# A change to a kernel

A Trainium2 kernel in raw Bass. Each change is traced through the code before it is run; then its result is given, and at the end why.

## The inputs

From the reference program:

~~~python
D_MODEL = 1024
BATCH = 1
SEQ = 256
DEPTH = 1
MIX_WIDTH = D_MODEL
SGU_GROUPS = 4
SGU_CH = D_MODEL // 8
SGU_WIDTH = SGU_GROUPS * SGU_CH
CHUNK = 128
DIFF_HEADS = 4
DIFF_QK_DIM = D_MODEL // 16
DIFF_V_DIM = 2 * DIFF_QK_DIM
DIFF_QK_WIDTH = DIFF_HEADS * 2 * DIFF_QK_DIM
DIFF_WIDTH = DIFF_HEADS * DIFF_V_DIM
Q_BLOCK = 128
IN_WIDTH = 2 * SGU_WIDTH + 2 * DIFF_QK_WIDTH + DIFF_WIDTH
MEM_LEN = 256
MEM_HEADS = 4
MEM_HEAD_DIM = D_MODEL // MEM_HEADS
MEM_WIDTH = MEM_HEADS * MEM_HEAD_DIM
N_GROUPS = 4
EXPERTS_PER_GROUP = 8
N_EXPERTS = N_GROUPS * EXPERTS_PER_GROUP
TOP_K = 2
D_EXPERT = D_MODEL // 2
EXPERT_BLOCK = 128
RMS_EPS = 1e-6
LN_EPS = 1e-5
DEPTH_2 = 2
N_A_LAYERS = (DEPTH_2 + 1) // 2
N_B_LAYERS = DEPTH_2 - N_A_LAYERS
HEAD_DIM = 64
MEM_WIDTH_2 = MEM_HEADS * HEAD_DIM
PRIMARY_WIDTH = D_MODEL - MEM_WIDTH_2
B_HEADS = PRIMARY_WIDTH // HEAD_DIM
CONV_CH = PRIMARY_WIDTH
CONV_WIDTH = 31
D_FF = 256 * ((8 * D_MODEL // 3 + 255) // 256)
MOBA_BLOCK = 256
def setup_inputs(seed=0):
    out = dict(first_inputs(seed))
    for name, value in second_inputs(seed + 1).items():
        if name != "x":
            out[name + "_2"] = value
    return out
def setup_inputs(seed=0):
    import zlib
    import numpy as np
    out = dict(_drawn_inputs(seed))
    spreads = {}
    factors = {'sgu_ln_b': 4.055,
     'lambda_k1': 4.47,
     'lambda_q2': 4.519,
     'norm_xq': 2.751,
     'norm_mem': 3.775,
     'b_router_group': 18.62,
     'b_router_expert': 7.278,
     'ffn1_norm_g_2': 8.0,
     'mix_norm_g_2': 8.0,
     'mem_norm_g_2': 8.0,
     'mem_q_norm_g_2': 8.0,
     'mem_k_norm_g_2': 8.0,
     'ffn2_norm_g_2': 8.0,
     'a_dw_bias_2': 33.752,
     'a_ln_g_2': 64.0,
     'a_ln_b_2': 64.0,
     'kv_norm_g_2': 36.081,
     'k_norm_g_2': 33.023,
     'b_q_norm_g_2': 40.185}
    for name, (base, spread) in spreads.items():
        noise = np.random.default_rng([zlib.crc32(name.encode()), seed]).standard_normal(out[name].shape)
        drawn = base * np.exp(spread * noise) if base else spread * noise
        out[name] = __import__('jax').numpy.asarray(drawn.astype(out[name].dtype))
    for name, factor in factors.items():
        out[name] = (out[name] * factor).astype(out[name].dtype)
    return out
~~~

## The kernel

This version passes the check below. Parts that the changes do not touch are left out, as marked.

~~~python
from contextlib import ExitStack
import concourse.bass as bass
import numpy as np
from concourse import mybir
P = 128
F32 = mybir.dt.float32
F32R = mybir.dt.float32r
BF16 = mybir.dt.bfloat16
I32 = mybir.dt.int32
U32 = mybir.dt.uint32
ALU = mybir.AluOpType
ACT = mybir.ActivationFunctionType
AX = mybir.AxisListType.X
TOK = 256
TT = TOK // P
D = 1024
KT = D // P
CW = 256
# ... lines 19 to 21 left out
D_FF = 2816
PAIRS = D_FF // CW
# ... lines 24 to 26 left out
EG = 4
# ... lines 28 to 33 left out
CAUSAL_W = 384
C_ID, C_ONES, C_BLK, C_ROT, C_LT, C_TRIL, C_ND, C_CAUSAL, C_SLOT, C_GRP, C_THR, C_FREQ, C_END = (
# ... lines 36 to 42 left out
    for half in (0, 64):
# ... lines 44 to 57 left out
    for half in (0, 64):
        c[half:half + 16, C_FREQ] = np.tile(freq, 2)
    return c
G_MIX, G_XQ, G_MEM, G_FFN1, G_MIX2, G_MEM2, G_FFN2, G_KV, G_LNG, G_LNB, G_DWB, G_SGUB, G_A = (
    0, 8, 16, 24, 40, 56, 72, 88, 96, 102, 108, 114, 118)
CONV_TAPS, CONV_TILES = 31, 6
TAP_GROUPS = [(j, 4) for j in range(0, CONV_TAPS, 4)]
PE_TAPS = 12
TAP_GROUPS += [(j, 2) for j in range(0, PE_TAPS, 4)]
DW_ROWS = CONV_TAPS * CONV_TILES
G_DW, G_HEAD = 128, 128 + DW_ROWS
# ... lines 69 to 107 left out
def build(nc, ins, consts, out):
# ... lines 109 to 112 left out
    ffn_starts = [starts[f"ffn{i}"] for i in range(4)]
    in_ffn = {c for s in ffn_starts for c in range(s, s + 3 * PAIRS)}
    with ExitStack() as ctx:
# ... lines 116 to 119 left out
        ps = [ctx.enter_context(nc.psum_tensor(f"bank{i}", [P, 512], F32)) for i in range(8)]
# ... lines 121 to 142 left out
        cst = sb("cst", [P, C_END])
# ... lines 144 to 156 left out
        before = cst[:, C_LT:C_LT + P]
# ... lines 158 to 202 left out
        nmax, psum_e, rsum = take(8), take(8), take(8)
# ... lines 204 to 214 left out
        half_rstd, kv_rstd, kv_sq, query_sq = take(2), take(2), take(2), take(2)
# ... lines 216 to 231 left out
        chunk_used = sem("chunk_used")
        evac_a, evac_v = sem("evac_a"), sem("evac_v")
        ss_ready, ms_ready, rt_ready, xn_ready = [sem(n) for n in ("ss_ready", "ms_ready", "rt_ready", "xn_ready")]
        tr_done, xhi_ready, xlo_ready = sem("tr_done"), sem("xhi_ready"), sem("xlo_ready")
        s_full, nm_ready, e_ready, p_ready, t_done, pt_ready, o_done, o_hi, o_evac = [sem(n) for n in (
# ... lines 237 to 245 left out
        h_ready = sem("h_ready")
        outer_half = sem("outer_half")
# ... lines 248 to 251 left out
        ffn_half, h_tile = sem("ffn_half"), sem("h_tile")
# ... lines 253 to 270 left out
        moe_done, out_done = sem("moe_done"), sem("out_done")
# ... lines 272 to 279 left out
        last_mix = starts["ffn2"] + 3 * PAIRS
        act_evac = set(range(0, 4)) | set(range(22, 26)) | set(range(last_mix, last_mix + 10))
        evac_count, seen = {}, {"a": 0, "v": 0}
        for c in linear:
            e = "a" if c in act_evac else "v"
            seen[e] += 1
# ... lines 286 to 291 stand in the diff
            a, col, kind = plan[c]
            if kind == "cols":
# ... lines 294 to 311 left out
        def prob_slot(u):
            if u >= 8 and u % 4 < 2:
                return xn[:, 0, 512 * (u % 4):512 * (u % 4) + 512]
            return prob[:, u % 2, :]
        def gate_sums(q):
            return FT * q if q < 1 else FT * (2 * q - 1)
        def stat_cols(u, tt=None):
            s = 2 * (u % 2 if u < 8 else u % 4)
            return slice(s, s + 2) if tt is None else slice(s + tt, s + tt + 1)
        def slot_free(u):
            return u // 2 if u < 8 else max(4, u - 7)
# ... lines 323 to 339 left out
        def _(sp):
# ... lines 341 to 352 left out
            def load_expert(x, parity, slot, sem_):
                a = ins[("w_gate", "w_up", "w_down")[slot // 2]][0].rearrange("e (p k) n -> p e (k n)", p=P)
                dst = expert_pair(parity, slot).rearrange("p (o s) n -> p o (s n)", o=1)
# ... lines 356 to 367 left out
            for slot in range(2 * SPLIT):
                sp.wait_ge(chunk_used, max(range(slot % SPLIT, moe_at, SPLIT)) + 1)
                if slot in PAIR_SECOND:
                    load_expert(1, 1, slot - 1, alt_in[slot - 1])
            sp.wait_ge(r_done, 1)
            sp.dma_start(mem2_w[:, :, :], ins["w_mem_kv_2"][1].rearrange("(k p) n -> p k n", p=P)).then_inc(in_m2r, 16)
# ... lines 374 to 376 left out
            sp.wait_ge(main["y_full"], 2 * EXPERTS - 2)
            for half, slot in enumerate(MEM2_SLOT):
                src = ins["w_mem_kv_2"][0].rearrange("(k p) n -> p k n", p=P)[:, :, CW * half:CW * half + CW]
                sp.dma_start(raw[:, slot, :].rearrange("p (k n) -> p k n", k=KT), src).then_inc(in_m2w[half], 16)
            for c in range(moe_at, moe_at + 4):
                load_chunk(c)
            sp.wait_ge(main["y_full"], 2 * EXPERTS)
            sp.wait_ge(extra_ready, 1)
            extra = sp.value_load(extra_i[0:1, 0:1], min_val=0, max_val=MAX_ROUNDS - 1)
            with sp.If(extra > 0):
                with sp.Fori(0, extra) as r:
                    with sp.Fori(0, EXPERTS) as x:
                        sp.wait_ge(over["spread"], EXPERTS * r + x + 1)
                        for slot in (0, 2, 4):
                            load_expert(x, 1, slot, over_in)
            for i in range(2):
                sp.wait_ge(m2_kv, 1 + i)
                load_chunk(moe_at + 4 + i)
            c = moe_at + RAW
            while c < n_chunks:
                if c - RAW in ffn_starts:
                    s = c - RAW
                    gate, up, down = (plan[s + j][0] for j in range(3))
                    with sp.Fori(1, PAIRS // 2) as i:
                        for j in range(RAW):
                            sp.wait_ge(lo_ready, s + 6 * i + (j - RAW + 1))
# ... lines 403 to 406 left out
                                src = down.rearrange("(k p) n -> p k n", p=P)[:, bass.ds(4 * i + 2 * half, 2), :]
                            sp.dma_start(chunk_slot(s + j, "cols" if j % 3 < 2 else "rows"), src).then_inc(raw_in[(s + j) % RAW], 16)
# ... lines 409 to 417 stand in the diff
            pool.dma_start(rows_b, taps[0:P]).then_inc(in_taps, 16)
            pool.dma_start(rows_c[0:DW_ROWS - P, :], taps[P:DW_ROWS]).then_inc(in_taps, 16)
# ... lines 420 to 437 left out
            pool.wait_ge(h_ready, 1)
# ... lines 439 to 442 left out
            pool.wait_ge(s_full, 12)
            pool.dma_start(mem2_a, ins["mem_2"][0].rearrange("(t p) d -> p t d", p=P)).then_inc(in_mem2, 16)
            pool.wait_ge(hlo_ready, 2)
            for g, (j0, tile) in enumerate(TAP_GROUPS):
# ... lines 447 to 449 left out
                for t in range(2):
                    first = G_DW + 6 * j0 + tile + t
                    dst = diag[:, 8 * (g % 2):8 * (g % 2) + 8, :].rearrange("p (j t) c -> p j t c", t=2)[:, 0:taps_n, t, :]
                    ins_ = pool.tensor_tensor(dst, ident.unsqueeze(1).broadcast_to([P, taps_n, P]),
                                              cols[:, first:first + 6 * (taps_n - 1) + 1:6].unsqueeze(2).broadcast_to([P, taps_n, P]),
# ... lines 455 to 457 left out
        def _(pe):
            n = {"turn": 0, "fresh": 0, "unit": 0, "head": 0, "out": 0, "hs": 0, "rot": 0}
            def split_product(dst, a_hi, a_lo, b_hi, b_lo, first, last):
                pe.matmul(dst, a_hi, b_hi, start=first, stop=False, skip_group_check=True)
                pe.matmul(dst, a_lo, b_hi, start=False, stop=False, skip_group_check=True)
# ... lines 463 to 481 stand in the diff
                for i in range(ahead):
                    tiles(i, 1).then_inc(tr_done, 1)
                for i in range(ahead, fills):
                    pe.wait_ge(xlo_ready, first + i - 1)
                    tiles(i, 0)
                    tiles(i, 1).then_inc(tr_done, 1)
                n["turn"] += fills
# ... lines 489 to 494 left out
            def linear_rows(c, x, fresh=False):
# ... lines 496 to 504 left out
                mm.then_inc(chunk_used, 1)
            def linear_cols(c, x, fresh=False):
# ... lines 507 to 515 left out
                mm.then_inc(chunk_used, 1)
            def start_linear(c):
                pe.wait_ge(lo_ready, c + 1)
                at = linear.index(c)
                if at >= 4:
                    e, count = evac_count[linear[at - 4]]
                    pe.wait_ge(evac_a if e == "a" else evac_v, count)
            def x_ready():
                pe.wait_ge(xlo_ready, n["turn"])
            def start_outer(c0):
                pe.wait_ge(lo_ready, c0 + 1)
                at = linear.index(c0)
                for c in linear[at - 4:at]:
                    e, count = evac_count[c]
                    pe.wait_ge(evac_a if e == "a" else evac_v, count)
            def linear_outer(c0, i, kp, x, tiles_ready=None, tts=range(TT)):
# ... lines 532 to 536 left out
                for j in range(2):
                    k = 2 * kp + j
                    if tiles_ready is not None:
                        pe.wait_ge(tiles_ready, k + 1)
                    for tt in tts:
                        for half in range(2):
# ... lines 543 to 550 stand in the diff
                u = n["unit"]
                if u >= 2:
                    pe.wait_ge(e_ready, u - 1)
                for cols_, pairs in parts:
                    for i, (q, k) in enumerate(pairs):
                        mm = pe.matmul(ps[4 + u % 2][:, cols_], q, k, start=i == 0, stop=i == len(pairs) - 1,
                                       skip_group_check=True)
                mm.then_inc(s_full, 1)
# ... lines 559 to 561 left out
            def turn_probs(p, blocks):
# ... lines 563 to 568 left out
                mm.then_inc(t_done, 1)
# ... lines 570 to 868 left out
            def attend(heads, beside=None):
                first, unit = n["head"], n["unit"]
# ... lines 871 to 881 left out
            def tap_group(g):
                j0, tile = TAP_GROUPS[g]
                last = min(CONV_TAPS if tile == 4 else PE_TAPS, CONV_TAPS) - 1
                pe.wait_ge(diag_ready, g + 1)
                for j in range(j0, min(j0 + 4, CONV_TAPS)):
                    for t in range(2):
# ... lines 888 to 894 stand in the diff
                        pe.matmul(ps[bank][:, :], zeros[:, 0:P], zeros[:, :], start=True, stop=False, skip_group_check=True)
                def gate_or_up(slot, j, bank, fresh):
# ... lines 897 to 905 left out
                def pair(i, phase, last, first=False):
                    cb = s + 3 * i
                    keys = last and before_last is not None
# ... lines 909 to 914 stand in the diff
                    gate_or_up(up, 0, ps[6], False).then_inc(up0_done, 1)
                    if first:
# ... lines 917 to 921 left out
                    gate_or_up(gate, 1, ps[5], False).then_inc(chunk_used, 1)
# ... lines 923 to 926 left out
                    gate_or_up(up, 1, ps[7], False).then_inc(chunk_used, 1)
# ... lines 928 to 934 left out
                    for j in range(2):
                        pe.wait_ge(hlo_ready, 2 * i + (b + j + 1))
                        for tt in range(TT):
                            for half in range(2):
# ... lines 939 to 946 stand in the diff
                if q >= 1:
                    pair(0, s % SPLIT, False, True)
                with pe.Fori(int(q >= 1), PAIRS - 1) as i:
                    pair(i, s % SPLIT, False)
                if before_last is not None:
                    before_last()
                pair(PAIRS - 1, s % SPLIT, True)
# ... lines 954 to 976 left out
            pe.wait_ge(evac_v, evac_count[c0 + 5][1])
# ... lines 978 to 984 left out
            pe.wait_ge(evac_v, evac_count[c0 + 6][1])
            pe.matmul(tap_bank[2][:, :], zeros[:, 0:P], zeros[:, :], start=True, stop=False, skip_group_check=True)
            attend([memory_head(0, head) for head in range(4)], taps_beside)
            for i, (sem_, count) in enumerate(((tap_done, 2 * CONV_TAPS), (conv_ready, 1), (conv_ready, 2))):
# ... lines 989 to 999 left out
            linear_outer(c0 + 7, 0, 3, 1, tts=(1,))
# ... lines 1001 to 1014 stand in the diff
                pe.wait_ge(sq_ready, hs + i + 1)
                for tt in range(TT):
# ... lines 1017 to 1021 left out
            def rotated(i):
                pe.wait_ge(evac_a, evac_count[c0 + i][1])
# ... lines 1024 to 1046 left out
            def beside_heads(step):
# ... lines 1048 to 1050 left out
                if step == 2:
                    linear_rows(c0 + 8, 1)
                    pe.wait_ge(hn_ready, hs + 1)
                    pe.wait_ge(evac_a, evac_count[c0 + 7][1])
# ... lines 1055 to 1058 left out
                if step == 6:
                    pe.wait_ge(evac_a, evac_count[c0 + 8][1])
# ... lines 1061 to 1064 left out
            pe.wait_ge(o_evac, n["out"])
            start_outer(c0 + 10)
# ... lines 1067 to 1073 stand in the diff
            n = {"warm": 0, "chunk": 0, "norm": 0, "turn": 0, "unit": 0, "head": 0, "ohi": 0, "hs": 0}
            def round_chunk(c):
                act.wait_ge(raw_in[c % RAW], landed(c))
                if c >= SPLIT:
                    act.wait_ge(chunk_used, c - SPLIT + 1)
# ... lines 1079 to 1086 left out
            def row_stats(src, ready=None):
                i = n["norm"]
                warm(ACT.Sqrt)
                if n["turn"]:
                    act.wait_ge(tr_done, n["turn"])
                for tt in range(TT):
                    if ready is not None:
                        act.wait_ge(*ready[tt])
                    act.activation(xn[:, tt, :], src[:, tt, :], ACT.Square,
                                   accum_out=sumsq[:, tt:tt + 1]).then_inc(ss_ready, 1)
                act.wait_ge(ms_ready, i + 1)
                act.activation(root, meansq, ACT.Sqrt).then_inc(rt_ready, 1)
                n["norm"] += 1
            def unscaled_stats(ready, x, gain):
                i = n["norm"]
                warm(ACT.Sqrt)
                act.wait_ge(*ready[0])
                act.activation(xn[:, 0, :], h[:, 0, :], ACT.Square, accum_out=sumsq[:, 0:1]).then_inc(ss_ready, 1)
                split_turned(x, gain)
                act.wait_ge(*ready[1])
                act.activation(xn[:, 1, :], h[:, 1, :], ACT.Square, accum_out=sumsq[:, 1:2]).then_inc(ss_ready, 1)
                act.wait_ge(ms_ready, i + 1)
                act.activation(root, meansq, ACT.Sqrt).then_inc(rt_ready, 1)
                n["norm"] += 1
# ... lines 1111 to 1120 left out
            def exps(width, src, scale, in_bank):
                u = n["unit"]
                act.wait_ge(nm_ready, u + 1)
                if in_bank:
                    act.wait_ge(t_done, slot_free(u))
                if width == CAUSAL_W:
                    parts = (slice(0, P), slice(P, CAUSAL_W))
                else:
                    parts = (slice(0, TOK), slice(TOK, 2 * TOK))
                for tt, cols_ in enumerate(parts):
                    ins_ = act.activation(prob_slot(u)[:, cols_], src[:, cols_], ACT.Exp, scale=scale,
                                          bias=nmax[:, stat_cols(u, tt)], accum_out=psum_e[:, stat_cols(u, tt)])
                ins_.then_inc(e_ready, 1)
                n["unit"] += 1
# ... lines 1135 to 1171 left out
            for c in range(10):
                round_to(c + 3)
                if c < 4:
                    used(c)
                    dst = (u_a if c < 2 else v_a)[:, :, (c % 2) * CW:(c % 2) * CW + CW]
# ... lines 1177 to 1195 left out
                    exps(CAUSAL_W, prob[:, n["unit"] % 2, :], 2.0 ** (-8.0 * (hd + 1) / 4), False)
# ... lines 1197 to 1254 left out
            for tt in range(TT):
                ins_ = act.activation(prob_t[:, 0, 4 * tt:4 * tt + 4], glog[:, 8 * tt:8 * tt + 4], ACT.Exp,
                                      bias=gneg[:, tt:tt + 1], accum_out=gsum[:, tt:tt + 1])
# ... lines 1258 to 1318 left out
            def swiglu(q, before_last=None, beside_first=None):
                s = ffn_starts[q]
                warm(ACT.Silu)
                round_to(s + 3)
                if beside_first is not None:
                    beside_first()
                if q >= 1:
                    act.wait_ge(row_made, q)
                    act.activation(scale_row, ps[7][:, 0:TOK], ACT.Copy).then_inc(row_ready, 1)
                sums = 1 if q < 1 else 2
                def gate_and_up(i):
                    for j in range(2):
                        if j == 0:
                            act.wait_ge(gate0_done, i + (PAIRS * q + 1))
                        else:
                            act.wait_ge(chunk_used, 3 * i + (s + 1))
                        act.activation(f_silu[:, j, :], ps[4 + j][:, TOK:2 * TOK], ACT.Copy).then_inc(gate_part, 1)
                        act.wait_ge(gsum_ready, 2 * sums * i + (gate_sums(q) + sums * (j + 1)))
                        act.activation(f_silu[:, j, :], f_silu[:, j, :], ACT.Silu).then_inc(silu_ready, 1)
                        if j == 0:
                            act.wait_ge(up0_done, i + (PAIRS * q + 1))
                        else:
                            act.wait_ge(chunk_used, 3 * i + (s + 2))
                        act.activation(f_prod[:, j, :], ps[6 + j][:, TOK:2 * TOK], ACT.Copy).then_inc(up_part, 1)
                with act.Fori(0, PAIRS // 2) as it:
                    for half in range(2):
                        gate_and_up(2 * it + half)
                        for j in range(3):
                            c0_ = s + 3 * half + 3 + j
                            act.wait_ge(raw_in[c0_ % RAW], 16 * it + landed(c0_))
                            act.wait_ge(chunk_used, 6 * it + (c0_ - SPLIT + 1))
                            act.activation(whi[:, c0_ % SPLIT, :], raw[:, c0_ % RAW, :], ACT.Copy).then_inc(hi_ready, 1)
                n["chunk"] = s + 3 * PAIRS
                if before_last is not None:
                    before_last()
                gate_and_up(PAIRS - 1)
                round_to(s + 3 * PAIRS + 2)
# ... lines 1356 to 1362 left out
            row_stats(h, ((h_tile, 1), (h_ready, 3)))
            mem2_out()
            split_turned(1, G_FFN1)
# ... lines 1366 to 1372 stand in the diff
                round_to(c0 + 2 * i + 4)
                used(c0 + 2 * i + 1)
# ... lines 1375 to 1380 left out
            def attend(widths, x, tiles, beside=None):
                first = n["head"]
                warm(ACT.Exp)
# ... lines 1384 to 1390 stand in the diff
                        beside(s)
                    if 2 <= s < len(widths) + 2:
                        copy_probs(widths[s - 2])
                    if s >= 5 and s % 2:
                        out_hi(x, tiles[(s - 5) // 2], 1, first + s - 3)
# ... lines 1396 to 1405 left out
            for ct in range(CONV_TILES + 1):
                if ct < CONV_TILES:
                    act.wait_ge(cn_ready, ct + 1)
                    act.activation(conv_sq[:, ct, :], conv_out[:, ct, :], ACT.Silu, scale=cols[:, G_LNG + ct:G_LNG + ct + 1],
                                   bias=cols[:, G_LNB + ct:G_LNB + ct + 1]).then_inc(csilu_ready, 1)
                if ct >= 1:
                    act.wait_ge(csilu_ready, ct)
                    act.activation(xhi[1][:, ct - 1, :], conv_sq[:, ct - 1, :], ACT.Copy).then_inc(chi_ready, 1)
# ... lines 1414 to 1422 stand in the diff
                used(c0 + i)
# ... lines 1424 to 1426 left out
                act.activation(dst, bank_rows(c0 + i), ACT.Copy,
# ... lines 1428 to 1463 left out
        def _(dve):
            n = {"chunk": 0, "norm": 0, "turn": 0, "unit": 0, "head": 0, "out": 0, "hs": 0, "rot": 0, "link": 0, "outer": 0}
            def link(ins_):
                n["link"] += 1
                ins_.then_inc(v_link, 1)
                dve.wait_ge(v_link, n["link"])
# ... lines 1470 to 1473 left out
            def split_to(c):
                while n["chunk"] < min(c, n_chunks) and not (n["chunk"] == moe_at and not n.get("moe")):
                    split_chunk(n["chunk"])
                    n["chunk"] += 1
            def row_scale():
                i = n["norm"]
                dve.wait_ge(ss_ready, 2 * i + 2)
                dve.tensor_scalar(meansq, sumsq, 1.0 / D, RMS_EPS, ALU.mult, ALU.add).then_inc(ms_ready, 1)
# ... lines 1482 to 1492 left out
            def split_turned(x, gain, kps=range(KT // 2)):
                for kp in kps:
# ... lines 1495 to 1505 left out
                    n["turn"] += 1
            def bank_rows(c):
                return linear_bank(c)[:, :].rearrange("p (t n) -> p t n", t=2)
            def used(c):
                dve.wait_ge(chunk_used, c + 1)
            def copy_out(c, dst):
                used(c)
                dve.tensor_copy(dst, bank_rows(c)).then_inc(evac_v, 1)
# ... lines 1514 to 1522 stand in the diff
                dve.wait_ge(evac_v, evac_count[c0 + 3][1])
                dve.tensor_copy(bn2[:, 0:1], rstd[:, 0:1]).then_inc(h_ready, 1)
            def causal_max(bias, mult, slope):
                u = n["unit"]
                slot, nm = prob_slot(u), nmax[:, stat_cols(u)]
                dve.wait_ge(s_full, u + 1)
                if slot_free(u):
                    dve.wait_ge(t_done, slot_free(u))
# ... lines 1531 to 1540 stand in the diff
                u = n["unit"]
                dve.wait_ge(s_full, u + 1)
                nm = nmax[:, stat_cols(u)]
                link(dve.tensor_reduce(nm, ps[4 + u % 2][:, :].rearrange("p (t n) -> p t n", t=2), AX, ALU.max, negate=True))
                dve.tensor_scalar(nm, nm, scale, None, ALU.mult).then_inc(nm_ready, 1)
                n["unit"] += 1
# ... lines 1547 to 1568 left out
            def out_lo(x, k0, tiles, head):
                dve.wait_ge(o_hi, n["olo"] + 1)
                dve.tensor_tensor(xlo[x][:, k0:k0 + tiles, :], out_bank(head)[:, 0:tiles * TOK].rearrange("p (a b) -> p a b", a=tiles),
                                  xhi[x][:, k0:k0 + tiles, :].bitcast(F32), ALU.subtract).then_inc(o_evac, 1)
# ... lines 1573 to 1654 left out
            for hd in range(4):
                slope = 2.0 ** (-8.0 * (hd + 1) / 4)
# ... lines 1657 to 1832 left out
            def expert_group(g, last):
                dve.wait_ge(main["sel"], g + 1)
                for tt in range(TT):
                    one = sel[:, tt, :].rearrange("p (e s) -> p e s", e=EG)
                    share = wgt[:, tt, bass.ds(g * EG, EG)].unsqueeze(2).broadcast_to([P, EG, SLOTS])
                    for rep in range(4):
                        dst = selw[:, tt, :].rearrange("p (e r s) -> p e r s", e=EG, r=4)[:, :, rep, :]
# ... lines 1840 to 1878 left out
            for tt in range(TT):
                for half in range(2):
                    dst = h[:, tt, half * 512:half * 512 + 512]
# ... lines 1882 to 1887 left out
            for tt in range(TT):
                ins_ = dve.scalar_tensor_tensor(h[:, tt, :], h[:, tt, :], rstd[:, tt:tt + 1], gain_b, ALU.mult, ALU.mult)
                ins_.then_inc(h_tile if tt == 0 else h_ready, 1)
            dve.wait_ge(h_ready, 3)
            def swiglu(q, beside_first=None):
# ... lines 1893 to 1898 left out
                def gate_sum(i, j):
                    dve.wait_ge(gate_part, 2 * i + (b + j + 1))
                    dve.tensor_tensor(f_silu[:, j, :], f_silu[:, j, :], ps[4 + j][:, 0:TOK], ALU.add).then_inc(gsum_ready, 1)
# ... lines 1902 to 1904 left out
                def hidden_tile(i, j):
                    dve.wait_ge(up_part, 2 * i + (b + j + 1))
                    dve.tensor_tensor(f_prod[:, j, :], f_prod[:, j, :], ps[6 + j][:, 0:TOK], ALU.add).then_inc(usum_ready, 1)
# ... lines 1908 to 1926 left out
                                              whi[:, c0_ % SPLIT, :].bitcast(F32), ALU.subtract).then_inc(lo_ready, 1)
                n["chunk"] = s + 3 * PAIRS
# ... lines 1929 to 1944 stand in the diff
            for layer in range(2):
                rows_ = k2_t[layer]
                link(dve.tensor_tensor(prob[:, layer, :].rearrange("p (t n) -> p t n", t=2), rows_, rows_, ALU.mult))
                ins_ = dve.tensor_reduce(kss[:, 8 * layer:8 * layer + 8], prob[:, layer, :].rearrange("p (g d) -> p g d", d=64),
                                         AX, ALU.add)
            link(ins_)
            dve.tensor_scalar(kms, kss, 1.0 / 64, RMS_EPS, ALU.mult, ALU.add).then_inc(m2_ms, 1)
            split_to(moe_at + 2)
# ... lines 1953 to 1980 left out
            for i in range(3):
# ... lines 1982 to 1989 left out
                dve.tensor_copy(bn2[:, 0:1], rstd[:, 0:1]).then_inc(evac_v, 1)
                dve.tensor_copy(bn2[:, 2:3], rstd[:, 0:1]).then_inc(evac_v, 1)
            split_to(c0 + 9)
            tap(8)
            head_norm(c0 + 6, qm_t[0], HG_MQ)
            def attend(widths, x, tiles, beside=None):
                unit, head = n["unit"], n["unit"] - 4
# ... lines 1997 to 2003 stand in the diff
                        probs(unit + s - 1, widths[s - 1])
                    if s >= 5 and s % 2:
                        out_lo(x, tiles[(s - 5) // 2], 1, head + s - 4)
                    if beside is not None:
# ... lines 2008 to 2017 left out
            dve.tensor_tensor(conv_out[:, 2:4, :], conv_out[:, 2:4, :],
                              linear_bank(c0 + 6)[:, :].rearrange("p (t n) -> p t n", t=2), ALU.add).then_inc(conv_ready, 1)
# ... lines 2020 to 2024 left out
            dve.tensor_scalar(prob[:, 1, 0:TOK], ps[7][:, 0:TOK], 1.0 / 768, RMS_EPS, ALU.mult, ALU.add).then_inc(cms_ready, 1)
# ... lines 2026 to 2033 left out
            split_to(c0 + 13)
            add_to_h(c0 + 7)
            split_turned(0, G_FFN2)
            row_scale()
# ... lines 2038 to 2043 stand in the diff
            dve.scalar_tensor_tensor(kv_sq, rstd, 1.0 / 64, rstd, ALU.mult, ALU.mult)
            swiglu(2, beside_first=lambda: split_turned(1, G_KV))
            split_turned(0, G_MIX2 + 8)
            row_scale()
            link(dve.scalar_tensor_tensor(query_sq, rstd, 1.0 / 64, rstd, ALU.mult, ALU.mult))
            c0 = ffn_starts[2] + 3 * PAIRS
# ... lines 2050 to 2132 left out
~~~

## The check

Each version is built for the chip and then run in the instruction-level simulator with its race detector on. The run must end, and the outputs must be finite and agree with the reference within bounds. A version can fail by a data race, a semaphore race, a deadlock, NaN or inf, wrong values, a read of memory that it has not written, or a refusal by the build. The simulator fills memory that was never written with NaN and refuses most reads of bytes that still belong to an earlier tile.

## Change 1, to the kernel above

~~~diff
--- before.py
+++ after.py
@@ -286,6 +286,10 @@
             evac_count[c] = (e, seen[e])
         def added(c0):
             return (evac_v, evac_count[c0 + 1][1]), (evac_v, evac_count[c0 + 3][1])
+        def banks_added(c0):
+            return tuple((evac_v, evac_count[c0 + i][1]) for i in range(4))
+        def updated(q):
+            return tuple((h_tile, 4 * q + (2 + i)) for i in range(4))
         def linear_bank(c):
             return ps[linear.index(c) % 4]
         def chunk_source(c):
@@ -409,9 +413,10 @@
                     c = s + 6 * (PAIRS // 2)
                 load_chunk(c)
                 c += 1
-            sp.wait_ge(h_ready, 9)
-            sp.dma_start(out[0].rearrange("(t p) d -> p t d", p=P), h[:, :, :]).then_inc(out_done, 16)
-            sp.wait_ge(out_done, 16)
+            for tt in range(TT):
+                sp.wait_ge(h_tile, 15 + 2 * tt)
+                sp.dma_start(out[0][tt * P:tt * P + P, :], h[:, tt, :]).then_inc(out_done, 16)
+            sp.wait_ge(out_done, 32)
         @block.gpsimd
         def _(pool):
             taps = ins["a_dw_kernel_2"][0].rearrange("j o (k p) -> (j o k) p", p=P)
@@ -463,19 +468,31 @@
                 return pe.matmul(dst, a_hi, b_lo, start=False, stop=last, skip_group_check=True)
             def turn(src, gained=True, kp0=0, fills=KT // 2):
                 first = n["turn"]
-                half_ready = gained if isinstance(gained[0], tuple) else ((gained[0], max(gained[1] - 1, 1)), gained)
+                quarters = isinstance(gained[0], tuple)
+                half_ready = gained if quarters else ((gained[0], max(gained[1] - 1, 1)), gained)
                 def tiles(i, tt):
                     for kk in range(2):
                         k = 2 * (kp0 + i) + kk
                         mm = pe.transpose(fill_bank(first + i)[:, kk * TOK + tt * P:kk * TOK + tt * P + P],
                                           src[:, tt, k * P:k * P + P], ident)
                     return mm
-                pe.wait_ge(*half_ready[0])
+                if not quarters:
+                    pe.wait_ge(*half_ready[0])
                 ahead = min(fills, 4 if first // 4 in WIDE_TURNS + (KV_TURN,) else 2)
                 if first // 4 != KV_TURN:
                     n["fresh"] = first + fills - KT // 2
                     if first:
                         pe.wait_ge(xlo_ready, first)
+                if quarters:
+                    for half in range(2):
+                        for tt in range(TT):
+                            pe.wait_ge(*half_ready[2 * tt + half])
+                            for i in range(2 * half, 2 * half + 2):
+                                mm = tiles(i, tt)
+                                if tt == TT - 1:
+                                    mm.then_inc(tr_done, 1)
+                    n["turn"] += fills
+                    return
                 for i in range(ahead):
                     tiles(i, 0)
                 pe.wait_ge(*half_ready[1])
@@ -543,8 +560,8 @@
                             mm = split_product(linear_bank(c0 + 2 * tt + half)[:, :], xhi[x][:, k, tt * P:tt * P + P],
                                                xlo[x][:, k, tt * P:tt * P + P], hi[:, j, half * 512:half * 512 + 512],
                                                lo[:, j, half * 512:half * 512 + 512], i == 0 and j == 0, i == 3 and j == 1)
-                        if i == 3 and j == 1 and tt == 0:
-                            mm.then_inc(outer_half, 1)
+                            if i == 3 and j == 1 and 2 * tt + half < 3:
+                                mm.then_inc(outer_half, 1)
                 if TT - 1 in tts:
                     mm.then_inc(chunk_used, 1)
             def scores(parts):
@@ -888,7 +905,7 @@
                         mm = pe.matmul(tap_bank[tile][:, t * TOK:t * TOK + TOK], diag[:, 8 * (g % 2) + 2 * (j % 4) + t, :],
                                        conv_in[:, tile + t, j:j + TOK], start=False, stop=j == last, skip_group_check=True)
                 mm.then_inc(diag_used, 1)
-            def swiglu(q, x, before_last=None, late_clear=False):
+            def swiglu(q, x, before_last=None, late_clear=False, beside_gate=None):
                 s, b = ffn_starts[q], FT * q
                 def clear():
                     for bank in range(4):
@@ -909,6 +926,8 @@
                     gate, up = phase % SPLIT, (phase + 1) % SPLIT
                     pe.wait_ge(lo_ready, cb + 1)
                     gate_or_up(gate, 0, ps[4], True).then_inc(gate0_done, 1)
+                    if first and beside_gate is not None:
+                        beside_gate()
                     pe.wait_ge(lo_ready, cb + 2)
                     if keys:
                         pe.wait_ge(m2_k, 1)
@@ -939,8 +958,8 @@
                                 mm = split_product(ps[2 * tt + half][:, :], hh_hi[:, j, tt * P:tt * P + P],
                                                    hh_lo[:, j, tt * P:tt * P + P], hi[:, j, half * 512:half * 512 + 512],
                                                    lo[:, j, half * 512:half * 512 + 512], False, last and j == 1)
-                            if last and j == 1 and tt == 0:
-                                mm.then_inc(ffn_half, 1)
+                                if last and j == 1 and 2 * tt + half < 3:
+                                    mm.then_inc(ffn_half, 1)
                     mm.then_inc(chunk_used, 1)
                 if not late_clear:
                     clear()
@@ -1001,14 +1020,13 @@
             for i in range(3):
                 linear_outer(c0 + 7, 1 + i, i, 1, clo_ready)
             keep_busy(2, ps[5])
-            turn(h, added(c0 + 7))
+            turn(h, banks_added(c0 + 7))
             swiglu(1, 0)
             keep_busy(2, ps[7])
-            turn(h, ((h_tile, 3), (h_ready, 6)))
-            turn(h, ((h_tile, 3), (h_ready, 6)))
-            swiglu(2, 0, late_clear=True)
+            turn(h, updated(1))
+            swiglu(2, 0, late_clear=True, beside_gate=lambda: turn(h, updated(1)))
             keep_busy(2, ps[7])
-            turn(h, ((h_tile, 4), (h_ready, 7)))
+            turn(h, updated(2))
             c0 = ffn_starts[2] + 3 * PAIRS
             hs = n["hs"]
             def token_sums(i):
@@ -1067,7 +1085,7 @@
             for i in range(4):
                 linear_outer(c0 + 10, i, i, 0)
             keep_busy(2, ps[5])
-            turn(h, added(c0 + 10))
+            turn(h, banks_added(c0 + 10))
             swiglu(3, 1)
         @block.scalar
         def _(act):
@@ -1366,7 +1384,7 @@
             act.wait_ge(m2_ms, 1)
             act.activation(krt, kms, ACT.Sqrt).then_inc(m2_root, 1)
             swiglu(0, mem2_keys)
-            row_stats(h, ((h_tile, 2), (h_ready, 4)))
+            row_stats(h, (updated(0)[1], updated(0)[3]))
             split_turned(0, G_MIX2)
             c0 = ffn_starts[0] + 3 * PAIRS
             for i in range(3):
@@ -1384,7 +1402,7 @@
                 for s in range(len(widths) + 4):
                     if s < len(widths):
                         if widths[s] == CAUSAL_W:
-                            exps(CAUSAL_W, prob_slot(n["unit"]), 1.0, False)
+                            exps(CAUSAL_W, prob_slot(n["unit"]), -1.0, False)
                         else:
                             full_exps(0.125)
                     if beside is not None:
@@ -1414,9 +1432,9 @@
             round_to(c0 + 13)
             unscaled_stats(added(c0 + 7), 0, G_FFN2)
             swiglu(1)
-            unscaled_stats(((h_tile, 3), (h_ready, 6)), 0, G_FFN1 + 8)
+            unscaled_stats((updated(1)[1], updated(1)[3]), 0, G_FFN1 + 8)
             swiglu(2, beside_first=lambda: split_turned(1, G_KV))
-            unscaled_stats(((h_tile, 4), (h_ready, 7)), 0, G_MIX2 + 8)
+            unscaled_stats((updated(2)[1], updated(2)[3]), 0, G_MIX2 + 8)
             c0 = ffn_starts[2] + 3 * PAIRS
             hs = n["hs"]
             def query_or_key(i, dst, gain):
@@ -1514,9 +1532,9 @@
             def add_to_h(c0):
                 n["outer"] += 1
                 for i in range(4):
-                    if i == 0:
-                        dve.wait_ge(outer_half, n["outer"])
-                    if i == 2:
+                    if i < 3:
+                        dve.wait_ge(outer_half, 3 * n["outer"] + (i - 2))
+                    else:
                         used(c0 + 3)
                     dst = h[:, i // 2, i % 2 * 512:i % 2 * 512 + 512]
                     dve.tensor_tensor(dst, dst, linear_bank(c0 + i)[:, :], ALU.add).then_inc(evac_v, 1)
@@ -1531,10 +1549,18 @@
                 link(dve.scalar_tensor_tensor(slot[:, 0:CAUSAL_W], ps[4 + u % 2][:, 0:CAUSAL_W], mult, bias,
                                               ALU.mult, ALU.add))
                 dve.tensor_reduce(nm[:, 0:1], slot[:, 0:P], AX, ALU.max, negate=True)
-                ins_ = dve.tensor_reduce(nm[:, 1:2], slot[:, P:CAUSAL_W], AX, ALU.max, negate=True)
-                if slope != 1.0:
-                    link(ins_)
-                    ins_ = dve.tensor_scalar(nm, nm, slope, None, ALU.mult)
+                link(dve.tensor_reduce(nm[:, 1:2], slot[:, P:CAUSAL_W], AX, ALU.max, negate=True))
+                dve.tensor_scalar(nm, nm, slope, None, ALU.mult).then_inc(nm_ready, 1)
+                n["unit"] += 1
+            def negated_max(bias, mult):
+                u = n["unit"]
+                slot, nm = prob_slot(u), nmax[:, stat_cols(u)]
+                dve.wait_ge(s_full, u + 1)
+                if slot_free(u):
+                    dve.wait_ge(t_done, slot_free(u))
+                for tt, cols_ in enumerate((slice(0, P), slice(P, CAUSAL_W))):
+                    ins_ = dve.tensor_tensor_reduce(slot[:, cols_], ps[4 + u % 2][:, cols_], bias[:, cols_], -mult, 3.0e38,
+                                                    ALU.add, ALU.min, nm[:, tt:tt + 1])
                 ins_.then_inc(nm_ready, 1)
                 n["unit"] += 1
             def full_max(scale):
@@ -1929,16 +1955,15 @@
                 hidden(PAIRS - 1)
                 split_to(s + 3 * PAIRS + 1)
                 for tt in range(TT):
-                    if tt == 0:
-                        dve.wait_ge(ffn_half, q + 1)
-                    else:
-                        dve.wait_ge(chunk_used, s + 3 * PAIRS)
                     for half in range(2):
+                        if 2 * tt + half < 3:
+                            dve.wait_ge(ffn_half, 3 * q + (2 * tt + half + 1))
+                        else:
+                            dve.wait_ge(chunk_used, s + 3 * PAIRS)
                         dst = h[:, tt, half * 512:half * 512 + 512]
-                        ins_ = dve.scalar_tensor_tensor(dst, ps[2 * tt + half][:, :],
-                                                        0.5 if q < 1 else half_rstd[:, tt:tt + 1], dst, ALU.mult, ALU.add)
-                    ins_.then_inc(h_tile if tt == 0 else h_ready, 1)
-                dve.wait_ge(h_ready, (4, 6, 7, 9)[q])
+                        dve.scalar_tensor_tensor(dst, ps[2 * tt + half][:, :], 0.5 if q < 1 else half_rstd[:, tt:tt + 1], dst,
+                                                 ALU.mult, ALU.add).then_inc(h_tile, 1)
+                dve.wait_ge(h_tile, 4 * q + 5)
             normed_rows(h)
             split_turned(1, G_FFN1)
             dve.wait_ge(m2_evac, EXPERTS // EG + 3)
@@ -1997,7 +2022,7 @@
                 for s in range(len(widths) + 4):
                     if s < len(widths):
                         if widths[s] == CAUSAL_W:
-                            causal_max(cst[:, C_CAUSAL:C_CAUSAL + CAUSAL_W], 0.125, 1.0)
+                            negated_max(cst[:, C_CAUSAL:C_CAUSAL + CAUSAL_W], 0.125)
                         else:
                             full_max(0.125)
                     if 1 <= s < len(widths) + 1:
@@ -2038,6 +2063,7 @@
             diagonal_scales()
             swiglu(1)
             split_turned(0, G_FFN1 + 8)
+            split_to(ffn_starts[2] + 2)
             row_scale()
             diagonal_scales()
             dve.tensor_copy(kv_rstd, rstd)
~~~

### Trace

1. Hunks in order.
- Helpers: `banks_added(c0)` gives four `evac_v` waits; `updated(q)` gives `h_tile` 4q+2..4q+5.
- SP: the output becomes two DMAs after `h_tile` 15 and 17, and `out_done` must reach 32.
- PE `turn`: a tuple argument takes a new path with four quarter waits.
- `linear_outer` and PE `swiglu`: `outer_half` and `ffn_half` rise 3 times instead of once.
- PE `swiglu(2)`: the KV turn moves behind the first gate matmul (`beside_gate`).
- ACT: stats wait on `h_tile`; causal `exps` takes scale -1.0.
- DVE: `add_to_h` and the `swiglu` residual wait per bank; `causal_max` loses its slope test; `negated_max` is new; `split_to(ffn_starts[2] + 2)` is added.

2. `h_tile` values. `normed_rows`' predecessor, the gain loop, raises `h_tile` to 1 at tt 0 and `h_ready` at tt 1. `swiglu(0)` then raises it to 2, 3, 4, 5; q=1 to 6..9; q=2 to 10..13; q=3 to 14..17. `updated(q)` matches, and so does the DVE wait `4 * q + 5`: 5, 9, 13, 17. Token tile 0 is whole at `updated(q)[1]` and tile 1 at `[3]`, which are the two entries the stats take.

3. Output. At q=3, `15 + 2 * tt` is 15 (both halves of tt 0) and 17 (both of tt 1). Rows `tt * P:tt * P + P` give token t·128+p, as the old rearrange did. DVE may write tile 1 while the first DMA reads tile 0; the bytes differ. Does sharing `out_done` between two DMAs matter? Only the full total of 32 is awaited, so no partial count is trusted.

4. `h_ready`. The residual no longer raises it, so after 3 only `add_to_h` does, reaching 5. Every printed wait above 3 (4, 6, 7, 9) is replaced. Waits in omitted lines cannot be checked. The turn after `swiglu(0)` is not printed; `row_stats` there belongs to the `normed_rows` style, unlike the unscaled turns whose tuples are all rewritten.

5. `ffn_half`. PE raises it after banks 0, 1, 2 in the last pair's j=1; DVE waits 3q+1, 3q+2, 3q+3, then `chunk_used >= s + 99 / 3 * 1`, which needs correcting: the line is `s + 3 * PAIRS`, with PAIRS = 2816/256 = 11, so s+33. MATMULs complete in program order, so each increment covers its bank. DVE reads bank 0 while PE writes bank 1: separate banks, no collision.

6. `outer_half`. At i==3, j==1 the order is (tt, half) = (0,0), (0,1), (1,0), with (1,1) covered by `chunk_used`. First `add_to_h`: `3 * 1 + (i - 2)` = 1, 2, 3, then `used(c0 + 3)`. The second gives 4, 5, 6. The call with `tts=(1,)` has i=0 and raises nothing. Counts agree.

7. `turn` quarter indices. Half 0 waits indices 0 and 2, then transposes i=0,1, k=0..3, columns 0..511. Half 1 waits 1 and 3 and takes i=2,3. `add_to_h` and the residual write index 2·tt+half, so each wait covers the columns read. `tr_done` rises once per i, at tt 1, four in all and in i order. For `banks_added`, c0+7..c0+10 and c0+10..c0+13 lie outside `act_evac`, whose last range ends at `last_mix`+9 (the second base starts at that 10th offset), so all are `evac_v`.

8. Do four fills without the `xlo_ready` wait overwrite a fill bank? The old path had that freedom only where `first // 4 in WIDE_TURNS + (KV_TURN,)`. The values and `fill_bank` are omitted. What prints: old q=1 cleared banks 0..3 right after its turn with no late clear, while q=2, with the KV turn, has `late_clear=True`. That fits ordinary wide fills in banks 4..7 and KV fills in 0..3. The wait `pe.wait_ge(xlo_ready, first)` remains for non-KV turns. No printed line shows a conflict.

9. Moved KV turn. PE now does gate j=0 into `ps[4]`, then the turn, then waits `lo_ready >= cb + 2`. Does this cycle? The gate needs lo of chunk s2, split by `split_to(s + 3 * PAIRS + 1)` at the end of DVE `swiglu(1)`, and the FFN split, which DVE does in `split_turned(0, G_FFN1 + 8)`. The KV turn needs `h_tile` 6..9, already met. The KV turn leaves `n["fresh"]` alone, so the gate's `fresh` base is unchanged. After it `n["turn"]` includes the KV fills before the rest of the first pair is traced.

10. Added `split_to(ffn_starts[2] + 2)` splits chunk s2+1 ahead of `row_scale`. ACT is blocked on `ms_ready` in `unscaled_stats` then, so has it rounded s2+1 already? ACT `swiglu(1)` ends with `round_to(s + 3 * PAIRS + 2)`, which reaches s2+1, as the two feed-forwards adjoin. DVE therefore proceeds and PE's up matmul has its operand. No cycle appears.

11. ACT order: `beside_first` runs `split_turned(1, G_KV)` before the first gate copy. It waits for KV `tr_done`, and PE reaches the turn without any ACT gate copy. DVE likewise raises what PE waits on first. Closed by the gate needing only `xlo_ready` and `lo_ready`.

12. `negated_max`. Read as (score + bias) × -0.125, with min from 3.0e38, it leaves slot = -(0.125·s + 0.125·bias) and nm = min(slot), the negated maximum. `exps` computes exp(-1.0·slot + nm) = exp(0.125·s - max). For a mask of 0 and a large negative number the eighth changes nothing; the constants' fill line is omitted. The Trainium skill does not state this instruction's argument order; the signs of scale, min and ACT scale all agree with this reading. One PSUM input and one SBUF input respect the PSUM page's limit of one PSUM tensor input for VectorE.

13. Ordering there. `t_done` and `s_full` waits are kept. Nothing on DVE reads slot back before ACT's `exps` has rewritten it, so the lost `link` is unneeded. `nm_ready` rides on the second instruction; both go through the strict FIFO VectorE queue, and the old slope-1.0 branch also signalled on its second reduction.

14. `causal_max` without the test: remaining printed slopes are 2^-2..2^-8, never 1.0, so the scaling branch was always taken. The `link` before `tensor_scalar` remains.

15. Weighing. No count or order breaks in the printed lines. The riskiest accesses are the unguarded four fills, resting on omitted bank choices, and the new reduction's operand semantics. The KV move, the likeliest deadlock, is closed by `split_to(ffn_starts[2] + 2)` after ACT's `round_to(s + 3 * PAIRS + 2)`. The forecast is a pass.

Verdict before the run: it passes the check (chance of passing: 75 in 100).

### Result

The version passed the check. It also gave the right result on a Trainium2 chip.

## Why change 1 passed

A near version produced NaN or inf:

~~~text
NonfiniteError: dt.float32@prob_set:[[1024, 128], [1, 128]]_acted has 8128 nonfinite elements, 49.609375%
~~~

From that version to this one (the hunks that bear on the fault; 16 others are left out):

~~~diff
--- before.py
+++ after.py
@@ -1385,5 +1403,5 @@
                     if s < len(widths):
                         if widths[s] == CAUSAL_W:
-                            exps(CAUSAL_W, prob_slot(n["unit"]), 1.0, False)
+                            exps(CAUSAL_W, prob_slot(n["unit"]), -1.0, False)
                         else:
                             full_exps(0.125)
@@ -1529,10 +1547,19 @@
                 if slot_free(u):
                     dve.wait_ge(t_done, slot_free(u))
+                link(dve.scalar_tensor_tensor(slot[:, 0:CAUSAL_W], ps[4 + u % 2][:, 0:CAUSAL_W], mult, bias,
+                                              ALU.mult, ALU.add))
+                dve.tensor_reduce(nm[:, 0:1], slot[:, 0:P], AX, ALU.max, negate=True)
+                link(dve.tensor_reduce(nm[:, 1:2], slot[:, P:CAUSAL_W], AX, ALU.max, negate=True))
+                dve.tensor_scalar(nm, nm, slope, None, ALU.mult).then_inc(nm_ready, 1)
+                n["unit"] += 1
+            def negated_max(bias, mult):
+                u = n["unit"]
+                slot, nm = prob_slot(u), nmax[:, stat_cols(u)]
+                dve.wait_ge(s_full, u + 1)
+                if slot_free(u):
+                    dve.wait_ge(t_done, slot_free(u))
                 for tt, cols_ in enumerate((slice(0, P), slice(P, CAUSAL_W))):
                     ins_ = dve.tensor_tensor_reduce(slot[:, cols_], ps[4 + u % 2][:, cols_], bias[:, cols_], -mult, 3.0e38,
                                                     ALU.add, ALU.min, nm[:, tt:tt + 1])
-                if slope != 1.0:
-                    link(ins_)
-                    ins_ = dve.tensor_scalar(nm, nm, slope, None, ALU.mult)
                 ins_.then_inc(nm_ready, 1)
                 n["unit"] += 1
@@ -1997,5 +2023,5 @@
                     if s < len(widths):
                         if widths[s] == CAUSAL_W:
-                            causal_max(cst[:, C_CAUSAL:C_CAUSAL + CAUSAL_W], 0.125, 1.0)
+                            negated_max(cst[:, C_CAUSAL:C_CAUSAL + CAUSAL_W], 0.125)
                         else:
                             full_max(0.125)
~~~

The easiest place to break was the sign of the causal scores. `negated_max` writes them with `-mult`, `ALU.add`, `ALU.min`, so masked entries become large positive numbers. The line that keeps this right is `exps(CAUSAL_W, prob_slot(n["unit"]), -1.0, False)`: with `nm` the minimum, the exponent is score minus maximum. The four-head loop, whose scales `2.0 ** (-8.0 * (hd + 1) / 4)` stay positive, keeps `causal_max`, with unnegated scores and `ALU.max, negate=True`.

The near version put the negating `tensor_tensor_reduce` inside `causal_max` itself and left every printed causal scale positive, `1.0` included, so masked entries gave a huge exponent. The message fits: 8128 = 128·127/2 of 128·128 = 16384 elements, the strict upper triangle of token tile 0's 128 columns. The row step 1024 fits `prob` (2·512), so the failing write is likely the first head of the four-head loop; the message does not name the unit.

The rule comes from the code: stored sign, reduction and Exp scale must flip together for every caller. The Trainium skill gives the affine `func(scale * in + bias)`, but not the operand order of `tensor_tensor_reduce`; the passing run and the right chip result support the reading used.

The trace in hindsight. Steps 12 and 14 decided it: signs of scale, minimum and Exp agree, and the sloped heads keep their own function. Step 15 misplaces one reason: the added `split_to(ffn_starts[2] + 2)` is not what closes the KV move, since `beside_gate()` stands ahead of `pe.wait_ge(lo_ready, cb + 2)` and the KV turn never waits for that chunk; the order in steps 9 and 11 is the reason. Several rest on left-out lines: step 8 guesses the fill banks, step 11's "needing only `xlo_ready` and `lo_ready`" depends on the unprinted body of `gate_or_up`, step 12 guesses the mask constants, and step 13's "Nothing on DVE reads slot back" depends on the unprinted `probs`. The pass supports the readings of the mask and of the reduction's operand order for this input, without showing the left-out lines; the four early fills raised no error in the simulator and gave the right result on the chip. Removing `split_to(ffn_starts[2] + 2)` was not run.

To carry over. When a score is stored negated to fuse its maximum into one instruction, check every caller of the changed helper: the Exp scale, the min or max and the masked entries must all change sign together.
